# A change to a kernel

A Trainium2 kernel in raw Bass. Each change is traced through the code before it is run; then its result is given, and at the end why.

## The inputs

From the reference program:

~~~python
D_MODEL = 1024
BATCH = 1
SEQ = 128
DEPTH = 2
DEC_BATCH = 1
DEC_SEQ = 256
PAST_LEN = 128
GRID_W = 64
D_CONV = 512
CONV_K = 31
N_HEADS = 8
QK_NOPE = 64
QK_ROPE = 32
QK_DIM = QK_NOPE + QK_ROPE
V_DIM = 64
Q_LORA = 256
KV_LORA = 128
N_GROUPS = 4
EXPERTS_PER_GROUP = 4
N_EXPERTS = N_GROUPS * EXPERTS_PER_GROUP
TOP_K_IN_GROUP = 2
D_EXPERT = 256
ROPE_BASE = 10000.0
Q_BLOCK = 128
EPS = 1e-6
IN_W = 2 * D_CONV + Q_LORA + KV_LORA + QK_ROPE + 2 * D_MODEL
kernel_name = 'hybrid_conv_mla_hmoe_diffusion_step'
~~~

The reference program's inputs, by name, type and shape:

~~~text
x_prompt: float32 [1, 128, 1024]
x_sample: float32 [1, 256, 1024]
cache_ckv: float32 [1, 2, 128, 128]
cache_krope: float32 [1, 2, 128, 32]
c: float32 [1, 1024]
c_ctx: float32 [1024]
w_ada: float32 [2, 1024, 6144]
b_ada: float32 [2, 6144]
norm1: float32 [2, 1024]
w_in: float32 [2, 1024, 3488]
q_lora_norm: float32 [2, 256]
w_uq: float32 [2, 256, 768]
kv_lora_norm: float32 [2, 128]
w_ukv: float32 [2, 128, 1024]
q_norm: float32 [2, 96]
k_norm: float32 [2, 96]
w_o: float32 [2, 512, 1024]
conv_dw: float32 [2, 31, 512]
conv_dw_b: float32 [2, 512]
conv_ln_g: float32 [2, 512]
conv_ln_b: float32 [2, 512]
w_pw2: float32 [2, 512, 1024]
w_out: float32 [2, 1024, 1024]
norm2: float32 [2, 1024]
w_group: float32 [2, 1024, 4]
b_group: float32 [2, 4]
w_expert: float32 [2, 1024, 16]
b_expert: float32 [2, 16]
w1: float32 [2, 16, 1024, 256]
w3: float32 [2, 16, 1024, 256]
w2: float32 [2, 16, 256, 1024]
~~~

## The kernel

This version passes the check below. Parts that the changes do not touch are left out, as marked.

~~~python
from contextlib import ExitStack
import numpy as np
import concourse.bass as bass
from concourse import mybir
F32 = mybir.dt.float32
I32 = mybir.dt.int32
F32R = mybir.dt.float32r
ALU = mybir.AluOpType
ACT = mybir.ActivationFunctionType
AX_X = mybir.AxisListType.X
P = 128
LAYERS = 2
D = 1024
KD = D // P
CTX, LAT, PAST = 128, 256, 128
TOK = CTX + LAT
# ... lines 17 to 20 left out
DC = 512
KC = DC // P
TAPS = 31
HALF = TAPS // 2
H, NOPE, ROPE, VD = 8, 64, 32, 64
# ... lines 26 to 31 stand in the diff
EPS = 1e-6
U_CTX = HALF
U_LAT = HALF + CTX + HALF
U_W = U_LAT + LAT + HALF
Z_W = U_W - 2 * HALF
Z_LAT = CTX + HALF
UNIT = 2048
SLOTS = 6
ADA_UNITS = 6 * D * KD // UNIT
ADA_FIRST = 2 * D * KD // UNIT
ADA_COLS = UNIT // KD
def pre_stream():
# ... lines 44 to 55 stand in the diff
            out += [(name, c), ("next", next(nxt))]
    return out
PRE = pre_stream()
PRE_AT = {e: n for n, e in enumerate(PRE)}
PRE_UNITS = len(PRE)
GROUP_UNITS = 3 * EPG
SPLIT = [e for e in PRE if e[0] in ("lat", "glu", "gate", "wo", "pw2", "wout")]
SPLIT_AT = {e: n for n, e in enumerate(SPLIT)}
PRE_SPLITS = len(SPLIT)
EARLY_SPLITS = SPLIT_AT[("wo", 0)]
PRE_PLACES, MOE_PLACES = 3, 4
# ... lines 67 to 79 left out
C_ID, C_ONE, C_TRI, C_SLOT, C_SEL, C_ROPE, C_ORD, C_ADA = 0, 128, 256, 384, 512, 514, 514 + 64, 514 + 68
# ... lines 81 to 84 left out
EXPERT_STEPS = [("split", 3), ("split", 4), ("places", 0), ("gate", 0), ("split", 5), ("turn", 0), ("split", 6),
                ("gate", 1), ("split", 7), ("split", 8), ("turn", 1), ("split", 9), ("gate", 2), ("split", 10),
                ("turn", 2), ("split", 11), ("gate", 3), ("split", 12), ("turn", 3), ("split", 13), ("gather", 0),
                ("split", 14), ("sum", 0), ("sum", 1), ("gather", 1)]
BACK_BANKS = (6, 4, 0, 1, 7, 5, 6, 4)
# ... lines 90 to 100 stand in the diff
        if bank is None:
            bank = add.next
            add.next = (add.next + 1) % add.banks
        jobs.append((name, index, bank, taker))
    turning = []
    def add_ada(entry):
        if turning:
            add("adaT", turning.pop(), "dve")
        if entry is not None:
            add("ada", entry, "dve")
            turning.append(entry)
    add.next, add.banks = 0, 8
    add("ss", 0, "act")
    for t in range(TT):
        add("lat", t, "dve")
# ... lines 116 to 141 stand in the diff
        if i >= 2:
# ... lines 143 to 151 stand in the diff
    for c in range(4):
        add("oT", c, "dve")
    for name, units, per in (("wo", 2, 4), ("pw2", 2, 4), ("wout", 4, 2)):
# ... lines 155 to 161 stand in the diff
    for j in range(2 * TT):
        add("hrow", j, "dve")
        if j == RANK_AFTER:
# ... lines 165 to 167 left out
JOB = {(n, i): k for k, (n, i, _, _) in enumerate(JOBS)}
FULL_JOBS = [j for j in JOBS if j[0] != "o"]
FULL = {(n, i): k for k, (n, i, _, _) in enumerate(FULL_JOBS)}
# ... lines 171 to 177 left out
def build(nc, wfirst, wpre, wmoe, x0, cond, par_in, const_in, x_out, ckv_out, kr_out):
    ctx = ExitStack()
    with ctx:
        def sem(name):
            return ctx.enter_context(nc.semaphore(name))
# ... lines 183 to 196 left out
        def v3(a, c):
            return a.rearrange("p (c n) -> p c n", c=c)
# ... lines 199 to 206 left out
        mod = v3(place("mod", 48 * 2), 48)
        amp = place("amp", 2 * KD * 2).rearrange("p (w c s) -> p w c s", w=2, c=KD)
        rs = place("rs", Z_W)
# ... lines 210 to 213 left out
        rounds, before = counts[0:1, 0:LAYERS], counts[0:1, LAYERS:2 * LAYERS + 1]
        h_hi = v3(place("h_hi", KD * TOK, F32R), KD)
        h_lo = v3(place("h_lo", KD * TOK, F32R), KD)
# ... lines 217 to 239 left out
        w_hi = [place(f"w_hi{n}", UNIT, F32R, at=att_at + 4 * 2 * UNIT * n) for n in range(PRE_PLACES)]
        w_lo = [place(f"w_lo{n}", UNIT, F32R, at=att_at + 4 * (2 * n + 1) * UNIT) for n in range(PRE_PLACES)]
# ... lines 242 to 305 left out
        ones = const[:, C_ONE:C_ONE + P]
# ... lines 307 to 313 left out
            return par[:, a:b]
        route_w = pf("route_w").rearrange("p (c n) -> p c n", c=KD)
        dw = pf("dw").rearrange("p (c n) -> p c n", c=KC)
# ... lines 317 to 322 stand in the diff
        set_up = sem("set_up")
        settled = sem("settled")
        cond_ready = sem("cond_ready")
# ... lines 326 to 333 left out
        gain2_ready = sem("gain2_ready")
        h_raw = sem("h_raw")
        h_hi_done = sem("h_hi_done")
# ... lines 337 to 344 left out
        layer_set = sem("layer_set")
        psum_full = sem("psum_full")
        taken = {"act": sem("psum_taken_by_act"), "dve": sem("psum_taken_by_dve")}
        sq_ready = sem("sq_ready")
        xn_ready = sem("xn_ready")
        h_ready = sem("h_ready")
# ... lines 351 to 356 left out
        conv_done = sem("conv_done")
# ... lines 358 to 400 left out
        def wait_full(eng, l, name, index=0):
            eng.wait_ge(psum_full, l * len(FULL_JOBS) + (FULL[(name, index)] + 1))
# ... lines 403 to 411 left out
        def make_hi(eng, base, use16, n):
            at = PRE_AT[SPLIT[n]]
            eng.wait_ge(w_landed[pre_slot(at)], use16 + turns_in(at))
            if n >= PRE_PLACES and n < EARLY_SPLITS or n >= EARLY_SPLITS + PRE_PLACES:
                eng.wait_ge(split_used, base + (n - PRE_PLACES + 1))
            nc.scalar.activation(w_hi[n % PRE_PLACES], slot(pre_slot(at)), ACT.Copy).then_inc(split_hi, 1)
        def make_lo(eng, base, n):
            eng.wait_ge(split_hi, base + (n + 1))
            nc.vector.tensor_tensor(w_lo[n % PRE_PLACES], slot(pre_slot(PRE_AT[SPLIT[n]])),
                                    w_hi[n % PRE_PLACES].bitcast(F32), ALU.subtract).then_inc(split_lo, 1)
        def lower(out, whole, leading):
            return nc.vector.tensor_tensor(out, whole, leading.bitcast(F32), ALU.subtract)
        block = ctx.enter_context(nc.Block())
        @block.sync
# ... lines 426 to 436 stand in the diff
                done = rounds_before(sp, l)
                base = splits_before(sp, l, done)
                raw_base = sp.snap(l * n_raw)
                for n, e in enumerate(PRE):
                    if n < SLOTS:
                        sp.wait_ge(raw_used, raw_base + (ADA_FIRST - SLOTS + n + 1))
                        sp.wait_ge(split_lo, base + 1)
                    elif PRE[n - SLOTS] in SPLIT_AT:
                        sp.wait_ge(split_lo, base + (SPLIT_AT[PRE[n - SLOTS]] + 2))
                    else:
                        raw = sum(e not in SPLIT_AT for e in PRE[:n - SLOTS + 1])
                        sp.wait_ge(raw_used, raw_base + (ADA_FIRST + raw))
                    sp.dma_start(slot(pre_slot(n)), wpre[l, n]).then_inc(w_landed[pre_slot(n)], 16)
                def experts(i, g, layers_first=False):
                    split_base = splits_before(sp, l, i)
                    if layers_first:
                        sp.wait_ge(raw_used, raw_base + (ADA_FIRST + n_raw))
                        settle(sp)
                    for m in range(GROUP_UNITS):
                        back = 0 if layers_first and m < SLOTS else m - SLOTS + 1
                        sp.wait_ge(split_lo, split_base + (PRE_SPLITS + back + 1))
                        sp.dma_start(slot(pre_slot(m)), wmoe[l, g, m]).then_inc(w_landed[pre_slot(m)], 16)
# ... lines 459 to 461 left out
                sp.wait_ge(routed, l + 1)
# ... lines 463 to 470 left out
            sp.wait_ge(x_moe, total * KD + 1)
            sp.dma_start(x_out, x[:, :, :]).then_inc(x_stored, 16)
            sp.wait_ge(x_stored, 16)
            sp.wait_ge(ckv_stored, 32 * LAYERS)
        @block.gpsimd
        def _(pool):
            pool.dma_start(par, par_in[0]).then_inc(par_loaded, 16)
            with pool.Fori(0, LAYERS) as l:
                pool.wait_ge(ckv_ready, l + 1)
                pool.dma_start(ckv_out[l], ckvT[:, 0:CTX]).then_inc(ckv_stored, 16)
# ... lines 481 to 485 left out
        def _(pe):
# ... lines 487 to 498 left out
            def product(out, lhs, rhs):
                n = len(lhs)
                for i in range(n):
                    m = mm(out, lhs[i], rhs[i], start=(i == 0), stop=(i == n - 1))
                    if i == 0 and n > 1:
                        first(m)
                return m
            def split_product(out, lhs, rhs, start=True, stop=True):
                n = len(lhs)
                for i, ((lh, ll), (rh, rl)) in enumerate(zip(lhs, rhs)):
                    for j, (a, b) in enumerate(((lh, rh), (lh, rl), (ll, rh))):
                        m = mm(out, a, b, start=(start and i == 0 and j == 0), stop=(stop and i == n - 1 and j == 2))
                        if i == 0 and j == 0:
                            first(m)
                return m
# ... lines 514 to 522 left out
            def ada_columns(out, place):
                for c in range(2):
                    m = mm(out[:, 2 * c:2 * c + 2], ada_rows[:, place, c * P:(c + 1) * P], sel, start=True, stop=True)
# ... lines 526 to 532 stand in the diff
                    pe.wait_ge(w_landed[n % SLOTS], 16 * (n // SLOTS + 1))
                    if n >= 2:
                        pe.wait_ge(ada_taken, n - 1)
                    ada_rows_of(slot(n % SLOTS), ps[:, n % 2, :]).then_inc(ada_full, 1)
                if n:
# ... lines 538 to 540 left out
                    held.append(raw_used)
                    ada_columns(ps[:, 2 + n % 2, :], (n - 1) % 2).then_inc(adaT_full, 1)
            assert not held
            with pe.Fori(0, LAYERS) as l:
# ... lines 545 to 549 left out
                def begin(name, index=0):
                    j = JOB[(name, index)]
                    bank = JOBS[j][2]
                    for n, i, b, _ in reversed(JOBS[:j]):
                        if b == bank:
                            wait_taken(pe, l, n, i)
                            break
                    return ps[:, bank, :]
                def raw_unit(kind, c):
# ... lines 559 to 568 stand in the diff
                def ada(entry):
                    if stage:
                        last = stage.pop()
                        out = begin("adaT", last)
                        wait_taken(pe, l, "ada", last)
                        ada_columns(out, JOB_ADA[last] % 2).then_inc(psum_full, 1)
                    if entry is not None:
                        w = raw_unit(*entry)
                        out = begin("ada", entry)
                        ada_rows_of(w, out).then_inc(psum_full, 1)
                        held.append(raw_used)
                        stage.append(entry)
                def square_sum(which):
                    out = begin("ss", which)
                    for c in range(KD):
                        pe.wait_ge(sq_ready, l * 2 * KD + (which * KD + c + 1))
                        m = mm(out[:, 0:TOK], ones, h[:, c, :], start=(c == 0), stop=(c == KD - 1))
                        if c == 0:
# ... lines 587 to 601 stand in the diff
                    w = split_unit("glu", c, KD)
                    for half, name in enumerate(("glu_a", "glu_b")):
# ... lines 604 to 610 stand in the diff
                        wait_taken(pe, l, "lat", TT - 1)
                    transposes(out, [cq[:, t, c * P:(c + 1) * P] if c < 2 else ckv[:, t, :] for t in range(TT)]
                               ).then_inc(psum_full, 1)
                for c in range(KD):
                    w = split_unit("gate", c, KD)
                    for half in range(2):
# ... lines 617 to 624 stand in the diff
                    t, half = divmod(j, 2)
                    out = begin("q", j)
                    if j == 0:
                        wait_taken(pe, l, "latT", 1)
                    n = H * QK // 2
                    product(out[:, 0:n], [cqT[:, c, t * P:(t + 1) * P] for c in range(2)],
                            [w[:, c * H * QK + half * n:c * H * QK + (half + 1) * n] for c in range(2)]
                            ).then_inc(psum_full, 1)
                held.append(raw_used)
                w = raw_unit("ukv", 0)
                for t in range(KT):
                    for half, name in enumerate(("k", "v")):
                        out = begin(name, t)
                        if t == 0 and half == 0:
                            wait_taken(pe, l, "latT", 2)
# ... lines 640 to 654 stand in the diff
                    if i == 0:
                        wait_taken(pe, l, "kT", H - 1)
                    keys = kT[0:QK, hd, 0:CTX] if t == 0 else kT[0:QK, hd, CTX:KEYS]
                    n = CTX if t == 0 else LAT + PAST
                    product(out[:, 0:n], [qT[0:QK, hd, t * P:(t + 1) * P]], [keys]).then_inc(psum_full, 1)
                def weigh(i):
                    hd, t = divmod(i, TT)
                    n = 1 if t == 0 else KT - 1
                    out = begin("pT", i)
# ... lines 664 to 666 left out
                    m.then_inc(psum_full, 1)
# ... lines 668 to 679 left out
                for i in range(H * TT + 2):
# ... lines 681 to 686 left out
                        last = turned
                    if i == 12:
                        out = begin("var")
# ... lines 690 to 699 stand in the diff
                        wait_taken(pe, l, "o", TT - 1)
                    transposes(out, [o[:, t, c * P:(c + 1) * P] for t in range(TT)]).then_inc(psum_full, 1)
                def widen(name, units, rhs, wait):
                    per = KD // units
                    for n in range(units):
                        w = split_unit(name, n, len(rhs))
                        for c in range(per):
                            out = begin(name, n * per + c)
                            if n + c == 0:
# ... lines 709 to 715 stand in the diff
                ada(None)
# ... lines 717 to 723 stand in the diff
                m.then_inc(psum_full, 1)
                for j in range(2 * TT):
                    t, half = divmod(j, 2)
                    out = begin("hrow", j)
                    transposes(out, [h[:, half * 4 + b, t * P:(t + 1) * P] for b in range(4)]).then_inc(psum_full, 1)
                    if j == RANK_AFTER:
                        out = begin("rank")
                        pe.wait_ge(onehot_ready, l + 1)
                        for t in range(TT + 1):
                            n = min(t + 1, TT)
                            m = product(out[:, t * 4:t * 4 + 4], [tri if j == t else ones for j in range(n)],
                                        [oh_g[:, j, :] for j in range(n)])
                        m.then_inc(psum_full, 1)
# ... lines 737 to 757 left out
                def group_round(i, last):
                    mbase = pe.snap(splits_before(pe, l, i) + PRE_SPLITS)
                    nxt = pe.snap(i + 1)
                    def up(e, half):
# ... lines 762 to 767 left out
                        hi, lo = v3(w_hi[m % MOE_PLACES], 4), v3(w_lo[m % MOE_PLACES], 4)
# ... lines 769 to 782 left out
                    def down(e):
# ... lines 784 to 786 left out
                        hi, lo = v3(w_hi[m % MOE_PLACES], 2), v3(w_lo[m % MOE_PLACES], 2)
# ... lines 788 to 822 left out
                with pe.Fori(0, n) as p:
                    i0 = pe.snap(done + p * GROUPS)
                    pe.wait_ge(x_moe, i0 * KD + 1)
# ... lines 826 to 829 left out
                    group_round(pe.snap(i0 + (GROUPS - 1)), last=True)
        @block.scalar
        def _(act):
            af = nc.scalar.activation
# ... lines 834 to 837 left out
                act.wait_ge(act_order, count[0])
            def rewind():
# ... lines 840 to 852 stand in the diff
                def norm(which):
                    for c in range(KD):
                        if which == 1:
                            wait_taken(act, l, "wout", c)
                        af(h[:, c, :], x[:, c, :], ACT.Square).then_inc(sq_ready, 1)
                    if which == 0:
                        hi(0)
                        hi(1)
                    wait_full(act, l, "ss", which)
                    af(rs[:, 0:TOK], ps_of("ss", which)[:, 0:TOK], ACT.Sqrt, bias=eps[:, 0:1],
                       scale=1.0 / D).then_inc(taken["act"], 1)
# ... lines 864 to 879 stand in the diff
                    wait_full(act, l, "lat", t)
                    src = ps_of("lat", t)
                    for n, (a, b) in enumerate(((0, QL), (QL, QL + KVL), (QL + KVL, QL + KVL + ROPE))):
                        dst = lat_ss[:, n * 3 + t:n * 3 + t + 1] if n < 2 else kr_ss[:, t:t + 1]
                        af(unused[:, t, a:b], src[:, a:b], ACT.Square, accum_out=dst)
                chain(af(unused[:, TT, 0:ROPE], pf("cache_kr"), ACT.Square, accum_out=kr_ss[:, TT:TT + 1]))
                af(lat_r[:, 0:3], lat_ss[:, 0:3], ACT.Sqrt, bias=eps[:, 0:1], scale=1.0 / QL)
                af(lat_r[:, 3:6], lat_ss[:, 3:6], ACT.Sqrt, bias=eps[:, 0:1], scale=1.0 / KVL).then_inc(lat_rms, 1)
                hi(3)
                hi(4)
                for c in range(KC):
# ... lines 891 to 893 left out
                    af(sig[:, c % 2, :], ps_of("glu_b", c)[:, 0:TOK], ACT.Sigmoid).then_inc(taken["act"], 1)
                    hi(5 + c)
                for c in range(2 * KD):
                    wait_full(act, l, "gate", c)
                    af(gates[:, c, :], ps_of("gate", c)[:, 0:TOK], ACT.Sigmoid).then_inc(taken["act"], 1)
# ... lines 899 to 901 left out
                for j in range(2 * TT):
# ... lines 903 to 907 left out
                    af(scratch[:, n_sq % 2, 0:H * QK // 2], src, ACT.Square).then_inc(squared, 1)
# ... lines 909 to 912 left out
                af(head_r[:, 0:24], head_ss[:, 0:24], ACT.Sqrt, bias=eps[:, 1:2], scale=1.0).then_inc(head_rooted, 1)
                for t in range(KT):
# ... lines 915 to 917 left out
                    af(scratch[:, n_sq % 2, :], src, ACT.Square).then_inc(squared, 1)
                    af(k[:, t, :, 0:NOPE], src.rearrange("p (h d) -> p h d", h=H), ACT.Copy).then_inc(taken["act"], 1)
                    n_sq += 1
                    wait_full(act, l, "v", t)
                    af(v[:, t, :], ps_of("v", t), ACT.Copy).then_inc(taken["act"], 1)
                act.wait_ge(head_summed, l * 2 + 2)
                af(head_r[:, 0:32], head_ss[:, 0:32], ACT.Sqrt, bias=eps[:, 0:1], scale=1.0 / QK).then_inc(head_rooted, 1)
                for hd in range(H):
                    wait_full(act, l, "qT", hd)
                    af(qT[0:QK, hd, :], ps_of("qT", hd)[0:QK, 0:TOK], ACT.Copy).then_inc(taken["act"], 1)
                for hd in range(H):
                    wait_full(act, l, "kT", hd)
                    af(kT[0:QK, hd, :], ps_of("kT", hd)[0:QK, :], ACT.Copy).then_inc(taken["act"], 1)
                wait_taken(act, l, "mean")
                af(u[:, :, HALF:HALF + Z_W], z[:, :, :], ACT.Square).then_inc(z_squared, 1)
# ... lines 933 to 940 left out
                def copy_pT(i):
# ... lines 942 to 944 left out
                    af(probsT[:, i % 2, 0:n], ps_of("pT", i)[:, 0:n], ACT.Copy).then_inc(taken["act"], 1)
# ... lines 946 to 956 left out
                for c in range(4):
                    wait_full(act, l, "oT", c)
                    af(oT_hi[:, c, :], ps_of("oT", c)[:, 0:TOK], ACT.Copy).then_inc(oT_hi_done, 1)
# ... lines 960 to 965 left out
                for c in range(KC):
                    af(cT_hi[:, c, 0:CTX], z[:, c, 0:CTX], ACT.Copy)
                    af(cT_hi[:, c, CTX:TOK], z[:, c, Z_LAT:Z_W], ACT.Copy).then_inc(cT_hi_done, 1)
                hi(EARLY_SPLITS + 3)
                hi(EARLY_SPLITS + 4)
                for c in range(KD):
                    act.wait_ge(sum_raw, l * KD + (c + 1))
                    af(h_hi[:, c, :], gates[:, c, :], ACT.Copy).then_inc(sum_hi_done, 1)
# ... lines 974 to 978 left out
                for j in range(2 * TT):
                    t, half = divmod(j, 2)
                    if j == 3:
                        act.wait_ge(ex_in, l + 1)
                        af(ex, ex, ACT.Exp).then_inc(ex_out, 1)
                    wait_full(act, l, "hrow", j)
                    af(hrow_hi[:, t, half * 512:(half + 1) * 512], ps_of("hrow", j), ACT.Copy).then_inc(hrow_hi_done, 1)
# ... lines 986 to 990 left out
                def gathered(i, half):
                    act.wait_ge(hg_full, i * 3 + (half + 1))
                    af(hg_hi[:, 4 * half:4 * half + 4, :], v3(ps[:, 4 + half, :], 4), ACT.Copy).then_inc(hg_hi_done, 1)
                def make_hi_of(i):
                    mbase = act.snap(splits_before(act, l, i) + PRE_SPLITS)
                    m16 = act.snap(landed16(act, l, i) + 16 * (PRE_UNITS // SLOTS))
                    def hi(m):
                        act.wait_ge(w_landed[pre_slot(m)], m16 + turns_in(m))
                        act.wait_ge(split_used, mbase + (m - MOE_PLACES + 1))
                        af(w_hi[m % MOE_PLACES], slot(pre_slot(m)), ACT.Copy).then_inc(split_hi, 1)
                    return hi
                def group_round(i, last):
                    hi = make_hi_of(i)
                    nxt = act.snap(i + 1)
                    def places(_):
                        act.wait_ge(pickT_full, i + 1)
                        af(pickT, ps[:, 6, 0:TOK], ACT.Copy).then_inc(pickT_taken, 1)
                    def silu(e):
# ... lines 1009 to 1011 left out
                        af(hs[:, e % 2, :], ps[:, 2 + e % 2, 0:FE], ACT.Silu).then_inc(silu_done, 1)
                    def hT(e):
# ... lines 1014 to 1016 left out
                        af(hT_hi[:, e % 2, :, :], v3(ps[:, 6 + e % 2, 0:FE], 2), ACT.Copy).then_inc(hT_hi_done, 1)
                    def total(half):
                        act.wait_ge(w2_done, i * EPG + EPG)
                        af(y_hi[:, half * 512:(half + 1) * 512], ps[:, half, :], ACT.Copy).then_inc(y_hi_done, 1)
# ... lines 1021 to 1025 left out
                with act.Fori(0, n) as p:
                    i0 = act.snap(done + p * GROUPS)
                    hi = make_hi_of(i0)
# ... lines 1029 to 1037 left out
        def _(dve):
            vt = nc.vector.tensor_tensor
            vs = nc.vector.tensor_scalar
            stt = nc.vector.scalar_tensor_tensor
# ... lines 1042 to 1052 left out
                dve.sem_clear(dve_order)
                count[0] = 0
            mark(nc.vector.memset(eps[:, 0:1], EPS))
# ... lines 1056 to 1062 stand in the diff
            def add_bias(out, src, bias):
                return vt(out, v3(src, 2), bias.unsqueeze(2).broadcast_to([P, 2, 2]), ALU.add)
            for n in range(ADA_FIRST + 1):
# ... lines 1066 to 1077 left out
            with dve.Fori(0, LAYERS) as l:
# ... lines 1079 to 1085 left out
                gain(0, "norm1").then_inc(layer_set, 1)
                def lo(n):
                    make_lo(dve, base, n)
                stage = []
                def ada(entry):
                    if stage:
                        kind, n = last = stage.pop()
                        wait_full(dve, l, "adaT", last)
                        c = 2 * n
                        out = mod[:, c:c + 2, :] if kind == "ada" else mod_next[:, c:c + 2, :]
                        b0 = c - 16 if kind == "ada" else 32 + c
                        add_bias(out, ps_of("adaT", last)[:, 0:4], pf("b_ada")[:, b0:b0 + 2]).then_inc(taken["dve"], 1)
                    if entry is not None:
                        wait_full(dve, l, "ada", entry)
                        order = JOB_ADA[entry]
                        if order >= 2:
                            wait_full(dve, l, "adaT", ADA_ORDER[order - 2])
                        copy(ada_rows[:, order % 2, :], ps_of("ada", entry)[:, 0:ADA_COLS]).then_inc(taken["dve"], 1)
                        stage.append(entry)
                def norm(which):
# ... lines 1106 to 1118 stand in the diff
                chain(nc.vector.reciprocal(lat_r, lat_r))
                for t in range(TT):
                    src = ps_of("lat", t)
                    vs(cq[:, t, :], src[:, 0:QL], lat_r[:, t:t + 1], None, ALU.mult)
                    vs(ckv[:, t, :], src[:, QL:QL + KVL], lat_r[:, 3 + t:4 + t], None, ALU.mult)
                    copy(kr[:, t, :], src[:, QL + KVL:QL + KVL + ROPE]).then_inc(taken["dve"], 1)
                mark(copy(kr[:, TT, :], pf("cache_kr")))
                lo(3)
                lo(4)
                taps_done = [0] * KC
                last_tap = [0] * KC
                def conv_taps(chunks, n):
                    for _ in range(n):
# ... lines 1132 to 1139 left out
                        else:
                            dve.wait_ge(dve_order, last_tap[c])
                            m = stt(z[:, c, :], src, dw[:, c, tap:tap + 1], z[:, c, :], ALU.mult, ALU.add)
                        taps_done[c] += 1
                        if sum(taps_done) == KC * TAPS:
                            m.then_inc(conv_done, 1)
                        else:
                            last_tap[c] = mark(m)
                for c in range(KC):
                    wait_full(dve, l, "glu_a", c)
                    wait_taken(dve, l, "glu_b", c)
                    src = ps_of("glu_a", c)
                    vt(u[:, c, U_CTX:U_CTX + CTX], src[:, 0:CTX], sig[:, c % 2, 0:CTX], ALU.mult)
# ... lines 1153 to 1159 stand in the diff
                    wait_full(dve, l, "latT", c)
                    part = pf("q_lora")[:, c:c + 1] if c < 2 else pf("kv_lora")
                    dst = cqT[:, c, :] if c < 2 else ckvT[:, 0:TOK]
                    vs(dst, ps_of("latT", c)[:, 0:TOK], part, None, ALU.mult).then_inc(taken["dve"], 1)
                wait_taken(dve, l, "latT", 2)
                nc.vector.memset(most, 0.0).then_inc(ckv_ready, 1)
# ... lines 1166 to 1173 stand in the diff
                    return a.unsqueeze(2).broadcast_to([P, a.shape[1], n])
                def bc_row(a, heads):
                    return a.unsqueeze(1).broadcast_to([P, heads, a.shape[1]])
                def rotate(rows, tile):
                    part = rows[:, :, NOPE:QK].rearrange("p h (a s f) -> p h a s f", a=2, s=2)
# ... lines 1179 to 1182 left out
                    vt(tmp[0], x1, cos, ALU.mult)
# ... lines 1184 to 1211 left out
                vt(hs4, hs4, kr_ss.unsqueeze(2).broadcast_to([P, KT, H]), ALU.add).then_inc(head_summed, 1)
# ... lines 1213 to 1231 left out
                wait_full(dve, l, "mean")
# ... lines 1233 to 1246 left out
                for i in range(H * TT + 2):
# ... lines 1248 to 1251 left out
                    if i == 14:
                        wait_taken(dve, l, "var")
                        chain(nc.vector.reciprocal(rs[:, :], rs[:, :]))
# ... lines 1255 to 1263 stand in the diff
                    vt(o[:, t, :].rearrange("p (h d) -> p h d", h=H), ps[:, 5 + t, :].rearrange("p (h d) -> p h d", h=H),
                       bc_head(row_sum[:, t * H:(t + 1) * H], VD), ALU.mult).then_inc(taken["dve"], 1)
                lo(EARLY_SPLITS)
                dve.wait_ge(ckv_stored, l * 32 + 32)
                for c in range(4):
                    dve.wait_ge(oT_hi_done, l * 4 + (c + 1))
                    lower(oT_lo[:, c, :], ps_of("oT", c)[:, 0:TOK], oT_hi[:, c, :]).then_inc(taken["dve"], 1)
                lo(EARLY_SPLITS + 1)
                lo(EARLY_SPLITS + 2)
                for c in range(KC):
                    dve.wait_ge(cT_hi_done, l * KC + (c + 1))
                    lower(cT_lo[:, c, 0:CTX], z[:, c, 0:CTX], cT_hi[:, c, 0:CTX])
                    m = lower(cT_lo[:, c, CTX:TOK], z[:, c, Z_LAT:Z_W], cT_hi[:, c, CTX:TOK])
                m.then_inc(conv_act, 1)
                splits = iter(range(EARLY_SPLITS + 3, PRE_SPLITS))
                for c in range(KD):
                    wait_full(dve, l, "wo", c)
                    vt(gates[:, KD + c, :], gates[:, KD + c, :], ps_of("wo", c)[:, 0:TOK], ALU.mult
# ... lines 1282 to 1288 stand in the diff
                for c in range(KD):
                    wait_full(dve, l, "pw2", c)
                    vt(gates[:, c, :], gates[:, c, :], ps_of("pw2", c)[:, 0:TOK], ALU.mult).then_inc(taken["dve"], 1)
                    wait_taken(dve, l, "pw2", c)
                    vt(gates[:, c, :], gates[:, c, :], gates[:, KD + c, :], ALU.add).then_inc(sum_raw, 1)
                    if c:
                        finish_sum(c - 1)
                    if c % 4 == 3:
# ... lines 1297 to 1303 stand in the diff
                        m = stt(x[:, c, a:b], ps_of("wout", c)[:, a:b], mod[:, 16 + c, st:st + 1], x[:, c, a:b],
                                ALU.mult, ALU.add)
                    m.then_inc(taken["dve"], 1)
                    if c % 2:
# ... lines 1308 to 1315 stand in the diff
                    return a.unsqueeze(2).broadcast_to([P, TT, 4])
                def one_hot(dst, src, m):
                    chain(vt(tie, src, b4(m), ALU.is_ge))
                    chain(stt(tie, tie, -8.0, order4.unsqueeze(1).broadcast_to([P, TT, 4]), ALU.mult, ALU.add))
                    chain(nc.vector.tensor_reduce(low, tie, AX_X, ALU.min))
                    return vt(dst, tie, b4(low), ALU.is_equal)
                wait_full(dve, l, "logit")
                vt(lg, ps_of("logit")[:, 0:TT * NR].rearrange("p (t n) -> p t n", t=TT),
# ... lines 1324 to 1341 left out
                vt(ex[:, :, 4], m2, m1, ALU.subtract).then_inc(ex_in, 1)
                chain(one_hot(oh_2, e_rest, m2))
                def rows_lo(js):
                    for j in js:
# ... lines 1346 to 1348 left out
                        lower(hrow_lo[:, t, a:b], ps_of("hrow", j), hrow_hi[:, t, a:b]).then_inc(taken["dve"], 1)
# ... lines 1350 to 1388 left out
                def make_lo_of(i):
                    mbase = dve.snap(splits_before(dve, l, i) + PRE_SPLITS)
                    def lo(m):
                        dve.wait_ge(split_hi, mbase + (m + 1))
                        lower(w_lo[m % MOE_PLACES], slot(pre_slot(m)), w_hi[m % MOE_PLACES]).then_inc(split_lo, 1)
                    return lo
                def group_round(i, g, last):
                    lo = make_lo_of(i)
                    nxt = dve.snap(i + 1)
                    def gated(e):
# ... lines 1399 to 1403 left out
                        stt(hm[:, e % 2, :], hs[:, e % 2, :], cwg[:, e:e + 1], ps[:, 2 + e % 2, FE:2 * FE],
                            ALU.mult, ALU.mult).then_inc(hm_ready, 1)
# ... lines 1406 to 1413 left out
                    def total(half):
                        dve.wait_ge(y_hi_done, i * 2 + (half + 1))
                        a, b = half * 512, (half + 1) * 512
                        lower(y_lo[:, a:b], ps[:, half, :], y_hi[:, a:b]).then_inc(y_dve, 1)
# ... lines 1418 to 1431 left out
                with dve.Fori(0, n) as p:
                    i0 = dve.snap(done + p * GROUPS)
                    make_pick(0)
                    lo = make_lo_of(i0)
# ... lines 1436 to 1440 left out
                    with dve.Fori(0, GROUPS - 1) as g:
                        group_round(dve.snap(i0 + g), g, last=False)
                    group_round(dve.snap(i0 + (GROUPS - 1)), None, last=True)
                    chain(vs(pos, pos, -float(P), None, ALU.add))
                    rewind()
def _fold(w, cols):
    kk, n = w.shape
    return w.reshape(kk // P, P, n // cols, cols).transpose(2, 1, 0, 3).reshape(n // cols, P, kk // P * cols)
def _unit(a):
    out = np.zeros((P, UNIT), np.float32)
    out[:, :a.shape[1]] = a
# ... lines 1452 to 1464 stand in the diff
    return np.stack([by[kind][n] for kind, n in PRE])
def _moe_units(w, l):
    w13 = np.concatenate([w["w1"][l], w["w3"][l]], axis=2)
    up = w13.reshape(EXPERTS, 2, 4, P, 2 * FE).transpose(0, 1, 3, 2, 4).reshape(EXPERTS, 2, P, UNIT)
    down = w["w2"][l].reshape(EXPERTS, 2, P, D).transpose(0, 2, 1, 3).reshape(EXPERTS, P, UNIT)
    return np.stack([np.stack([up[g * EPG + e, half] if kind == "up" else down[g * EPG + e] for kind, e, half in GROUP])
                     for g in range(GROUPS)])
def _columns(a):
    return a.reshape(-1, P).T
# ... lines 1474 to 1487 left out
    return np.concatenate([parts[n] for n, _ in _FIELDS], axis=1)
# ... lines 1489 to 1525 left out
~~~

## The check

Each version is built for the chip and then run in the instruction-level simulator with its race detector on. The run must end, and the outputs must be finite and agree with the reference within bounds. A version can fail by a data race, a semaphore race, a deadlock, NaN or inf, wrong values, a read of memory that it has not written, or a refusal by the build. The simulator fills memory that was never written with NaN and refuses most reads of bytes that still belong to an earlier tile.

## Change 1, to the kernel above

~~~diff
--- before.py
+++ after.py
@@ -26,6 +26,7 @@
 QK = NOPE + ROPE
 NF = ROPE // 4
 QL, KVL = 256, 128
+LAT_W = QL + KVL + ROPE
 GROUPS, EPG = 4, 4
 EXPERTS = GROUPS * EPG
 FE = 256
@@ -44,12 +45,10 @@
     ada = iter(range(ADA_FIRST, ADA_UNITS))
     out = [("lat", 0), ("lat", 1)]
     for c in range(KC):
-        out += [("glu", c), ("ada", next(ada))]
+        out += [("glu", c), ("ada", next(ada)), ("ada", next(ada))]
     for c in range(KD):
-        out.append(("gate", c))
-        if c < KD - 2:
-            out.append(("ada", next(ada)))
-    out += [("uq", 0), ("ukv", 0)] + [("ada", n) for n in ada]
+        out += [("gate", c), ("ada", next(ada))]
+    out += [("uq", 0), ("ukv", 0)]
     nxt = iter(range(ADA_FIRST))
     for name, n in (("wo", 2), ("pw2", 2), ("wout", 4)):
         for c in range(n):
@@ -90,11 +89,14 @@
 def group_steps(last):
     return [(kind, n) for kind, n in EXPERT_STEPS
             if not (last and (kind == "gather" or kind == "split" and n >= GROUP_UNITS))]
-def ada_after(kind, c):
+def adas_after(kind, c):
     n = PRE_AT[(kind, c)] + 1
-    return PRE[n] if n < PRE_UNITS and PRE[n][0] in ("ada", "next") else None
+    out = []
+    while n < PRE_UNITS and PRE[n][0] in ("ada", "next"):
+        out.append(PRE[n])
+        n += 1
+    return out
 RANK_AFTER = 2
-ADA_AT = {1 + 4 * n: e for n, e in enumerate(PRE[PRE_AT[("ukv", 0)] + 1:PRE_AT[("wo", 0)]])}
 def pre_jobs():
     jobs = []
     def add(name, index, taker, bank=None):
@@ -116,26 +118,27 @@
     for c in range(KC):
         add("glu_a", c, "dve")
         add("glu_b", c, "act")
-        add_ada(ada_after("glu", c))
+        for e in adas_after("glu", c):
+            add_ada(e)
     for c in range(3):
         add("latT", c, "dve")
     for c in range(KD):
         add("gate", 2 * c, "act")
         add("gate", 2 * c + 1, "act")
-        if c < KD - 2:
-            add_ada(ada_after("gate", c))
+        for e in adas_after("gate", c):
+            add_ada(e)
     add_ada(None)
     for j in range(2 * TT):
         add("q", j, "act")
     for t in range(KT):
         add("k", t, "act")
         add("v", t, "act")
+    add("mean", 0, "dve")
     for h in range(H):
         add("qT", h, "act")
     for h in range(H):
         add("kT", h, "act")
     add.next, add.banks = 0, 5
-    add("mean", 0, "dve")
     for i in range(H * TT + 2):
         if i < H * TT:
             add("s", i, "act")
@@ -143,9 +146,6 @@
             add("pT", i - 2, "dve" if i % 2 == 0 else "act")
         if i == 12:
             add("var", 0, "act")
-        if i in ADA_AT:
-            add_ada(ADA_AT[i])
-    add_ada(None)
     for t in range(TT):
         add("o", t, "dve", 5 + t)
     add.next, add.banks = 0, 8
@@ -155,7 +155,8 @@
         for n in range(units):
             for c in range(per):
                 add(name, n * per + c, "dve")
-            add_ada(ada_after(name, n))
+            for e in adas_after(name, n):
+                add_ada(e)
     add_ada(None)
     add("ss", 1, "act")
     add("logit", 0, "dve")
@@ -317,6 +318,7 @@
         def slot(s, n=1):
             return ring[:, s * UNIT:(s + n) * UNIT]
         loaded = sem("loaded")
+        x_loaded = sem("x_loaded")
         par_loaded = sem("par_loaded")
         w_landed = [sem(f"w_landed{s}") for s in range(SLOTS)]
         raw_used = sem("raw_used")
@@ -426,11 +428,12 @@
         def _(sp):
             sp.dma_start(cond_sb[:, :, :], cond).then_inc(loaded, 16)
             sp.dma_start(const[:, :], const_in).then_inc(loaded, 16)
-            sp.dma_start(x[:, :, :], x0).then_inc(loaded, 16)
             for n in range(ADA_FIRST):
                 if n >= SLOTS:
                     sp.wait_ge(raw_used, n - SLOTS + 1)
                 sp.dma_start(slot(n % SLOTS), wfirst[n]).then_inc(w_landed[n % SLOTS], 16)
+                if n == 3:
+                    sp.dma_start(x[:, :, :], x0).then_inc(x_loaded, 16)
             sp.wait_ge(set_up, 1)
             n_raw = PRE_UNITS - PRE_SPLITS
             with sp.Fori(0, LAYERS) as l:
@@ -526,7 +529,7 @@
                     if c == 0:
                         first(m)
                 return m
-            pe.wait_ge(loaded, 48)
+            pe.wait_ge(loaded, 32)
             pe.wait_ge(condp_ready, 1)
             for n in range(ADA_FIRST + 1):
                 if n < ADA_FIRST:
@@ -559,10 +562,11 @@
                     at = PRE_AT[(kind, c)]
                     pe.wait_ge(w_landed[pre_slot(at)], base16 + turns_in(at))
                     return slot(pre_slot(at))
-                def split_unit(kind, c, chunks):
+                def split_unit(kind, c, chunks, width=None):
                     n = SPLIT_AT[(kind, c)]
                     wait_made(pe, base, n)
-                    hi, lo = v3(w_hi[n % PRE_PLACES], chunks), v3(w_lo[n % PRE_PLACES], chunks)
+                    used = chunks * width if width else UNIT
+                    hi, lo = (v3(a[n % PRE_PLACES][:, 0:used], chunks) for a in (w_hi, w_lo))
                     return lambda a, b: [(hi[:, d, a:b], lo[:, d, a:b]) for d in range(chunks)]
                 def pairs(hi, lo, chunks, a, b):
                     return [(hi[:, d, a:b], lo[:, d, a:b]) for d in range(chunks)]
@@ -587,15 +591,13 @@
                             first(m)
                     m.then_inc(psum_full, 1)
                 square_sum(0)
-                wq = split_unit("lat", 0, KD)
-                wk = split_unit("lat", 1, KD)
+                lat = split_unit("lat", 0, 4, LAT_W)(0, LAT_W) + split_unit("lat", 1, 4, LAT_W)(0, LAT_W)
                 for t in range(TT):
                     out = begin("lat", t)
                     if t == 0:
                         pe.wait_ge(h_ready, l * KD + KD)
                     rows = pairs(h_hi, h_lo, KD, t * P, (t + 1) * P)
-                    split_product(out[:, 0:QL], rows, wq(0, QL))
-                    split_product(out[:, QL:QL + KVL + ROPE], rows, wk(0, KVL + ROPE)).then_inc(psum_full, 1)
+                    split_product(out[:, 0:LAT_W], rows, lat).then_inc(psum_full, 1)
                 held.extend([split_used, split_used])
                 tokens = pairs(h_hi, h_lo, KD, 0, TOK)
                 for c in range(KC):
@@ -604,7 +606,8 @@
                         out = begin(name, c)
                         split_product(out[:, 0:TOK], w(half * P, (half + 1) * P), tokens).then_inc(psum_full, 1)
                     held.append(split_used)
-                    ada(ada_after("glu", c))
+                    for e in adas_after("glu", c):
+                        ada(e)
                 for c in range(3):
                     out = begin("latT", c)
                     if c == 0:
@@ -617,8 +620,8 @@
                         out = begin("gate", 2 * c + half)
                         split_product(out[:, 0:TOK], w(half * P, (half + 1) * P), tokens).then_inc(psum_full, 1)
                     held.append(split_used)
-                    if c < KD - 2:
-                        ada(ada_after("gate", c))
+                    for e in adas_after("gate", c):
+                        ada(e)
                 ada(None)
                 w = raw_unit("uq", 0)
                 for j in range(2 * TT):
@@ -640,15 +643,15 @@
                         product(out[:, 0:512], [ckvT[:, t * P:(t + 1) * P]], [w[:, half * 512:(half + 1) * 512]]
                                 ).then_inc(psum_full, 1)
                 held.append(raw_used)
+                out = begin("mean")
+                pe.wait_ge(conv_done, l + 1)
+                product(out[:, 0:Z_W], [ones] * KC, [z[:, c, :] for c in range(KC)]).then_inc(psum_full, 1)
                 for n, (name, tiles) in enumerate((("qT", TT), ("kT", KT))):
                     pe.wait_ge(qk_ready, l * 2 + (n + 1))
                     for hd in range(H):
                         out = begin(name, hd)
                         transposes(out[0:QK, :], [q[:, t, hd, :] if n == 0 else k[:, t, hd, :] for t in range(tiles)]
                                    ).then_inc(psum_full, 1)
-                out = begin("mean")
-                pe.wait_ge(conv_done, l + 1)
-                product(out[:, 0:Z_W], [ones] * KC, [z[:, c, :] for c in range(KC)]).then_inc(psum_full, 1)
                 def scores(i):
                     hd, t = divmod(i, TT)
                     out = begin("s", i)
@@ -690,10 +693,7 @@
                         pe.wait_ge(z_squared, l + 1)
                         product(out[:, 0:Z_W], [ones] * KC, [u[:, c, HALF:HALF + Z_W] for c in range(KC)]
                                 ).then_inc(psum_full, 1)
-                    if i in ADA_AT:
-                        ada(ADA_AT[i])
                 attend(H * TT - 1, *last)
-                ada(None)
                 for c in range(4):
                     out = begin("oT", c)
                     if c == 0:
@@ -709,7 +709,8 @@
                                 wait()
                             split_product(out[:, 0:TOK], w(c * P, (c + 1) * P), rhs).then_inc(psum_full, 1)
                         held.append(split_used)
-                        ada(ada_after(name, n))
+                        for e in adas_after(name, n):
+                            ada(e)
                 widen("wo", 2, pairs(oT_hi, oT_lo, 4, 0, TOK), lambda: wait_taken(pe, l, "oT", 3))
                 widen("pw2", 2, pairs(cT_hi, cT_lo, KC, 0, TOK), lambda: pe.wait_ge(conv_act, l + 1))
                 widen("wout", 4, pairs(h_hi, h_lo, KD, 0, TOK), lambda: pe.wait_ge(merged, l * KD + KD))
@@ -717,7 +718,7 @@
                 square_sum(1)
                 out = begin("logit")
                 for c in range(KD):
-                    pe.wait_ge(h_raw, l * 2 * KD + (KD + c + 1))
+                    pe.wait_ge(h_raw, l * KD + (c + 1))
                     for t in range(TT):
                         m = mm(out[:, t * NR:(t + 1) * NR], h[:, c, t * P:(t + 1) * P], route_w[:, c, :],
                                start=(c + t == 0), stop=(c == KD - 1 and t == TT - 1))
@@ -840,13 +841,14 @@
                 if count[0]:
                     act.sem_clear(act_order)
                     count[0] = 0
-            act.wait_ge(loaded, 48)
+            act.wait_ge(loaded, 32)
             af(cond_sb[:, :, :], cond_sb[:, :, :], ACT.Silu).then_inc(cond_ready, 1)
             act.wait_ge(set_up, 1)
             with act.Fori(0, LAYERS) as l:
                 done = rounds_before(act, l)
                 base = splits_before(act, l, done)
                 base16 = landed16(act, l, done)
+                act.wait_ge(x_loaded, 16)
                 act.wait_ge(x_moe, done * KD + 1)
                 def hi(n):
                     make_hi(act, base, base16, n)
@@ -864,16 +866,10 @@
                     act.wait_ge(gain2_ready if which else layer_set, l + 1)
                     for c in range(KD):
                         act.wait_ge(xn_ready, l * 2 * KD + (which * KD + c + 1))
+                        out, done_sem = (h, h_raw) if which else (h_hi, h_hi_done)
                         for st, (a, b) in enumerate(((0, CTX), (CTX, TOK))):
-                            m = af(h[:, c, a:b], h[:, c, a:b], ACT.Identity, scale=amp[:, which, c, st:st + 1],
-                                   bias=mod[:, 24 * which + c, st:st + 1])
-                        m.then_inc(h_raw, 1)
-                        if which == 0 and c:
-                            act.wait_ge(h_raw, l * 2 * KD + c)
-                            af(h_hi[:, c - 1, :], h[:, c - 1, :], ACT.Copy).then_inc(h_hi_done, 1)
-                    if which == 0:
-                        act.wait_ge(h_raw, l * 2 * KD + KD)
-                        af(h_hi[:, KD - 1, :], h[:, KD - 1, :], ACT.Copy).then_inc(h_hi_done, 1)
+                            m = af(out[:, c, a:b], h[:, c, a:b], ACT.Identity, bias=mod[:, 24 * which + c, st:st + 1])
+                        m.then_inc(done_sem, 1)
                 norm(0)
                 hi(2)
                 for t in range(TT):
@@ -1056,7 +1052,7 @@
             mark(nc.vector.memset(eps[:, 1:2], EPS * QK))
             chain(nc.vector.memset(condp[:, :, :], 0.0))
             nc.vector.memset(before, 0).then_inc(set_up, 1)
-            dve.wait_ge(loaded, 48)
+            dve.wait_ge(loaded, 32)
             dve.wait_ge(cond_ready, 1)
             copy(condp[:, :, 0:2], cond_sb[:, :, :]).then_inc(condp_ready, 1)
             rewind()
@@ -1106,13 +1102,20 @@
                     wait_taken(dve, l, "ss", which)
                     chain(nc.vector.reciprocal(rs[:, 0:TOK], rs[:, 0:TOK]))
                     for c in range(KD):
-                        vt(h[:, c, :], x[:, c, :], rs[:, 0:TOK], ALU.mult).then_inc(xn_ready, 1)
+                        for st, (a, b) in enumerate(((0, CTX), (CTX, TOK))):
+                            m = stt(h[:, c, a:b], x[:, c, a:b], amp[:, which, c, st:st + 1], rs[:, a:b],
+                                    ALU.mult, ALU.mult)
+                        m.then_inc(xn_ready, 1)
                 lo(0)
                 lo(1)
+                dve.wait_ge(layer_set, l + 1)
                 norm(0)
                 for c in range(KD):
                     dve.wait_ge(h_hi_done, l * KD + (c + 1))
-                    lower(h_lo[:, c, :], h[:, c, :], h_hi[:, c, :]).then_inc(h_ready, 1)
+                    for st, (a, b) in enumerate(((0, CTX), (CTX, TOK))):
+                        m = stt(h_lo[:, c, a:b], h[:, c, a:b], mod[:, c, st:st + 1],
+                                h_hi[:, c, a:b].bitcast(F32), ALU.add, ALU.subtract)
+                    m.then_inc(h_ready, 1)
                 chain(nc.vector.memset(u[:, :, :], 0.0))
                 lo(2)
                 dve.wait_ge(lat_rms, l + 1)
@@ -1153,7 +1156,8 @@
                     vt(u[:, c, U_LAT:U_LAT + LAT], src[:, CTX:TOK], sig[:, c % 2, CTX:TOK], ALU.mult
                        ).then_inc(taken["dve"], 1)
                     lo(5 + c)
-                    ada(ada_after("glu", c))
+                    for e in adas_after("glu", c):
+                        ada(e)
                     conv_taps(c + 1, CONV_GLU[c])
                 copy(ckvT[:, TOK:KEYS], pf("cache_ckv"))
                 for c in range(3):
@@ -1166,8 +1170,8 @@
                 for c in range(KD):
                     if 9 + c < EARLY_SPLITS:
                         lo(9 + c)
-                    if c < KD - 2:
-                        ada(ada_after("gate", c))
+                    for e in adas_after("gate", c):
+                        ada(e)
                     conv_taps(KC, (KC * TAPS - CONV_EARLY + KD - 1) // KD)
                 ada(None)
                 def bc_head(a, n):
@@ -1255,9 +1259,6 @@
                         for c in range(KC):
                             m = vt(z[:, c, :], z[:, c, :], rs[:, :], ALU.mult)
                         m.then_inc(z_normed, 1)
-                    if i in ADA_AT:
-                        ada(ADA_AT[i])
-                ada(None)
                 dve.wait_ge(pv_done, l * H * TT + H * TT)
                 chain(nc.vector.reciprocal(row_sum, row_sum))
                 for t in range(TT):
@@ -1282,7 +1283,8 @@
                        ).then_inc(taken["dve"], 1)
                     if c % 4 == 3:
                         lo(next(splits))
-                        ada(ada_after("wo", c // 4))
+                        for e in adas_after("wo", c // 4):
+                            ada(e)
                 def finish_sum(c):
                     dve.wait_ge(sum_hi_done, l * KD + (c + 1))
                     lower(h_lo[:, c, :], gates[:, c, :], h_hi[:, c, :]).then_inc(merged, 1)
@@ -1297,7 +1299,8 @@
                         if c == KD - 1:
                             finish_sum(c)
                         lo(next(splits))
-                        ada(ada_after("pw2", c // 4))
+                        for e in adas_after("pw2", c // 4):
+                            ada(e)
                 for c in range(KD):
                     wait_full(dve, l, "wout", c)
                     for st, (a, b) in enumerate(((0, CTX), (CTX, TOK))):
@@ -1308,8 +1311,10 @@
                         for n in splits:
                             lo(n)
                             break
-                        ada(ada_after("wout", c // 2))
+                        for e in adas_after("wout", c // 2):
+                            ada(e)
                 gain(1, "norm2").then_inc(gain2_ready, 1)
+                dve.wait_ge(gain2_ready, l + 1)
                 ada(None)
                 norm(1)
                 def b4(a):
@@ -1452,13 +1457,12 @@
     return out[None]
 def _pre_units(w, l):
     w_in = w["w_in"][l]
-    i0, i1, i3 = 2 * DC, 2 * DC + QL, 2 * DC + QL + KVL + ROPE
+    i0, i3 = 2 * DC, 2 * DC + LAT_W
     glu = w_in[:, :i0].reshape(D, 2, KC, P).transpose(0, 2, 1, 3).reshape(D, i0)
-    latent = np.zeros((D, 256), np.float32)
-    latent[:, :i3 - i1] = w_in[:, i1:i3]
+    latent = _fold(w_in[:, i0:i3], LAT_W).reshape(P, 2, 4 * LAT_W)
     ukv = w["w_ukv"][l].reshape(KVL, H, NOPE + VD)
     ukv = np.concatenate([ukv[:, :, :NOPE].reshape(KVL, -1), ukv[:, :, NOPE:].reshape(KVL, -1)], axis=1)
-    by = {"lat": np.concatenate([_fold(w_in[:, i0:i1], 256), _fold(latent, 256)]), "glu": _fold(glu, 256),
+    by = {"lat": np.concatenate([_unit(latent[:, n]) for n in range(2)]), "glu": _fold(glu, 256),
           "gate": _fold(w_in[:, i3:], 256), "uq": _unit(_fold(w["w_uq"][l], H * QK)[0]), "ukv": _unit(ukv),
           "pw2": _fold(w["w_pw2"][l], 512), "wo": _fold(w["w_o"][l], 512), "wout": _fold(w["w_out"][l], 256),
           "ada": _fold(w["w_ada"][l], ADA_COLS), "next": _fold(w["w_ada"][(l + 1) % LAYERS], ADA_COLS)}
~~~

### Trace

1. The hunks, in order.
- `LAT_W` = 256+128+32 = 416.
- `pre_stream`: two `ada` units after each `glu`, one after each `gate`, none after `ukv`.
- `ada_after` becomes `adas_after`, which returns a list; `ADA_AT` goes.
- `pre_jobs`: list loops; `mean` moves before `qT`; no adas in attention.
- `x_loaded`: the x load moves behind the fourth first-layer weight; `loaded` drops from 48 to 32.
- PE: `split_unit` gains a width; `lat` becomes one 416-column product; `ada` loops; `mean` moves; the `h_raw` wait changes.
- ScalarE: an `x_loaded` wait; norm writes `h_hi` directly for which=0.
- VectorE: `amp` folded into `h`; `h_lo` by `stt`; waits on `layer_set` and `gain2_ready`; `ada` loops.
- Host: `lat` packing.

2. Unit counts. `ADA_FIRST` = 2·1024·8/2048 = 8 and `ADA_UNITS` = 24, so there are 16 ada units. The stream consumes 4·2 + 8·1 = 16, so `next(ada)` neither runs dry nor leaves any over. `PRE_UNITS` stays 2+4+8+16+2+8+8 = 48, `PRE_SPLITS` stays 22, and `n_raw` stays 26.

3. x load. Does any engine read `x` before it lands? ScalarE squares `x` after `act.wait_ge(x_loaded, 16)`. VectorE reads it after `wait_taken(dve, l, "ss", which)`, which follows those squares through PE and ScalarE. Both remaining `loaded` DMAs must complete for 32. These printed readers are covered.

4. `lat`. Each unit has 4·416 = 1664 columns, at most 2048, and the output is 416 fp32, at most 512, so one bank holds it. The host fold gives (1, 128, 3328), reshaped to (128, 2, 1664); each half carries four K-chunks. `split_unit("lat", 0, ...)` followed by unit 1 gives eight pairs against the eight rows of `h_hi`/`h_lo`. One start per output replaces two in that bank. Consistent.

5. Norm. For which=0 ScalarE writes `h_hi` = h + mod and VectorE forms (h + mod) − `h_hi`, with `mod[:, c]` at the same index (24·0 + c). VectorE's `h` is complete, since `h_hi_done` follows ScalarE's wait on `xn_ready`. Does `amp` arrive in time? `dve.wait_ge(layer_set, l + 1)` and `dve.wait_ge(gain2_ready, l + 1)` order the gains before the `stt` reads. `h_raw` now rises only in which=1, 8 per layer, matching `l * KD + (c + 1)`.

6. Job order around `mean`. PE issues it after `v` and before `qT`, as in `pre_jobs`. Its taker is VectorE, and the `qT`/`kT` jobs between belong to ScalarE, so VectorE's counts keep their order.

7. The new stream positions, with six slots: n=0 lat0, 1 lat1, 2 glu0, 3 ada8, 4 ada9, 5 glu1, 6 ada10, 7 ada11, 8 glu2, 9 ada12, 10 ada13, 11 glu3. Formerly glu3 was n=8. For the sync queue in layer 0, with `raw_base` 0: n=6 waits for lat0's split, n=7 for lat1's, n=8 for glu0's. n=9 has `PRE[3]` = ada8, which is not in `SPLIT_AT`; raw = 1, so it waits for `raw_used` ≥ 9. n=10 has `PRE[4]` = ada9, raw = 2, so it waits for `raw_used` ≥ 10. n=11 can only be issued after both, because these waits stand in program order on the sync engine.

8. Do hi(3) and hi(4) still start? SPLIT[3] is glu1 (n=5) and SPLIT[4] is glu2 (n=8). n=8 needs `lo(2)`, which VectorE issues right after the `h_lo` loop. `split_used` ≥ 1 and ≥ 2 come from the lat increments held for the next matmuls, the first of each of glu0's two products. That part moves.

9. hi(5) at c=0. ScalarE runs the sigmoid of `glu_b` 0 and then `hi(5 + c)`. `make_hi` takes SPLIT[5] = glu3, at n=11, and executes `eng.wait_ge(w_landed[pre_slot(at)], use16 + turns_in(at))`. The body of `turns_in` is left out; the wait is for unit 11's landing. So hi(5) waits for the sync queue to pass n=9 and n=10.

10. VectorE at c=0. It takes `glu_a` 0, then runs `lo(5 + c)`, then `for e in adas_after("glu", c): ada(e)`. `lo(5)` waits for `split_hi` ≥ base + 6, which is hi(5). Until then VectorE cannot copy ada8's rows into `ada_rows`.

11. PE after glu0. For ada8 the `stage` is empty, so it issues the rows, then `held.append(raw_used)`, so that increment rides on a later matmul. For ada9, `stage` holds ada8, so before anything else comes `wait_taken(pe, l, "ada", last)`, which needs VectorE's copy of ada8. VectorE's takes so far are three `lat` and one `glu_a`; the fifth is that copy. PE therefore stops with `raw_used` at 8, its eight set-up increments.

12. Could `raw_used` reach 10 some other way? `first` is left out, but even if ada8's increment fired at once, ada9's rows are issued only after that `wait_taken`. The sync queue's 10 would still be missing.

13. The closed ring: the sync engine waits at n=9 for `raw_used` 9; PE waits at adaT of ada8 for VectorE's copy; VectorE waits in `lo(5)` for `split_hi`; ScalarE waits in hi(5) for unit 11; unit 11 waits behind the sync engine's n=9. Before the change glu3 was n=8, whose slot only needed glu0's split, and n=6 and n=7 needed only the lat splits, so the load that hi(5) waits for did not wait for any ada unit of the stream.

14. Later places. The gate loop also has VectorE run `lo(9+c)` before its ada calls, but layer 0 stops at the first glu turn and does not reach it. The widen loops and `gain2_ready` are not reached either.

15. Weighing. Steps 2 to 6 turn up no earlier fault in the printed lines. The cycle of step 13 holds on every schedule, since each link is a wait in an engine's program order; it is met in layer 0 at the first `glu` chunk. The forecast is that the run stops there with every engine waiting.

Verdict before the run: it deadlocks (chance of passing: 3 in 100).

### Result

The version deadlocked.

~~~text
DeadlockException: Deadlock detected!
simulate(): machine quiescent with 14 timeline(s) still parked — deadlock:
  Core 0: PE waits for DVE, DVE waits for ACT, ACT waits for SP, SP waits for PE.
  The program has branches, so an instruction said to be still to come may never run.
  Core 0: PE is stuck at I-1221 (Matmult, kernel.py:528): psum_taken_by_dve (Sem135) is 4 and must be >= 5. DVE I-5509 (TensorCopy, kernel.py:1127) adds 1 on each pass of its loop, and DVE is stuck in that loop at I-5538; 109 more instructions would add to it.
  Core 0: DVE is stuck at I-5538 (TensorTensor, kernel.py:422): split_hi (Sem118) is 5 and must be >= 6. ACT I-4219 (Activation, kernel.py:419) adds 1 on each pass of its loop, and ACT is stuck in that loop at I-4325; 45 more instructions would add to it.
  Core 0: ACT is stuck at I-4325 (RegisterAlu, just before kernel.py:419): w_landed1 (Sem104) is 48 and must be >= 64. SP I-207 (DMACopy, kernel.py:452) adds 16 on each pass of its loop, and SP is stuck in that loop at I-7182; 13 more instructions would add to it.
  Core 0: SP is stuck at I-7182 (FusedRegOps, just before kernel.py:452): raw_used (Sem109) is 8 and must be >= 9. PE I-1221 (Matmult, kernel.py:528) would add 1, but PE is stuck at it; 25 more instructions would add to it.
  Core 
~~~

## Trying a fix

Step 13 found this ring: PE wants `psum_taken_by_dve` 5, DVE's `lo(5)` wants `split_hi` 6, ACT's `hi(5)` wants `w_landed1` 64, SP wants `raw_used` 9. The repair puts VectorE's ada takes before `lo(5 + c)`, keeping the new stream.

~~~diff
--- before.py
+++ after.py
@@ -1156,7 +1156,7 @@
                     vt(u[:, c, U_LAT:U_LAT + LAT], src[:, CTX:TOK], sig[:, c % 2, CTX:TOK], ALU.mult
                        ).then_inc(taken["dve"], 1)
-                    lo(5 + c)
                     for e in adas_after("glu", c):
                         ada(e)
+                    lo(5 + c)
                     conv_taps(c + 1, CONV_GLU[c])
                 copy(ckvT[:, TOK:KEYS], pf("cache_ckv"))
~~~

VectorE now copies both ada rows first, so PE reaches the next `glu`, whose matmul carries the second `raw_used`; unit 11 can land. Units 14, 16 and 18 follow alike. In the gate loop `hi(9)` needs only ada unit 15, already taken, and later splits need increments that ride matmuls free to issue. Take order is unchanged. The moved `mean`, whose bank `qT` 7 reuses, and left-out lines remain the risk. Chance of passing: 80 in 100.

The patched version passed the check.

The pass confirms that the reorder cures the ring; the patched version was not run on a chip. It gives up making the low half of the split ahead of the ada takes. "`hi(9)` needs only ada unit 15" is false: unit 20 also waits for `gate` 0's split, by `SPLIT_AT[PRE[n - SLOTS]] + 2`, and `hi(9)` rests on left-out lines. The gate loop keeps `lo(9 + c)` first and passed so.

## Why change 1 failed

The rule is the code's own program order and waits: no engine may wait for a later load before doing the work that frees the slots ahead of it. In the original, `lo(5 + c)` stood in the same place, but `glu` 3 was unit 8 and its load waited for no `ada` unit of the stream. A chip would likely hang too: the Trainium skill's architecture page gives each engine its own stream, synchronized only through semaphores.

The trace in hindsight. The forecast of a deadlock was right. Steps 7 to 13 decided it, and the message reports the same four links. Step 9 rested on the left-out body of `turns_in`, and the count of 8 in step 11 on the left-out `first`; the message settles both, with 64 wanted on `w_landed1` and I-1221 named as the instruction that would add 1 to `raw_used`. The norm, `lat` and `mean` edits weighed in steps 3 to 6 also stand in the patched version, which passed, so the check found no second fault behind the ring.

To carry over. When a change puts more units into a shared load stream, recompute which earlier unit each load's slot waits for, then check in every engine's program order that no engine waits for a later load before doing the work that frees the slots ahead of it.
